# A change to a kernel

A Trainium2 kernel in raw Bass. Each change is traced through the code before it is run; then its result is given, and at the end why.

## The inputs

From the reference program:

~~~python
D_MODEL = 1024
BATCH = 1
SEQ = 256
DEPTH = 2
N_A_LAYERS = DEPTH // 2
N_B_LAYERS = DEPTH - N_A_LAYERS
HEAD_DIM = 64
MIX_WIDTH = D_MODEL
MAIN_WIDTH = 3 * MIX_WIDTH // 4
MEM_WIDTH = MIX_WIDTH // 4
CONV_CH = MAIN_WIDTH
CONV_K = 3
N_FOX_HEADS = MAIN_WIDTH // HEAD_DIM
FOX_WIDTH = N_FOX_HEADS * HEAD_DIM
N_MEM_HEADS = MEM_WIDTH // HEAD_DIM
N_MEM = 256
Q_BLOCK = 128
PEER_HEADS = 8
PEER_NKEYS = 128
PEER_N = PEER_NKEYS * PEER_NKEYS
PEER_DKEY = 256
PEER_HALF = PEER_DKEY // 2
PEER_TOPK = 16
PEER_CHUNK = 128
EPS = 1e-6
kernel_name = "yoco_shortconv_fox_memxattn_peer"
_drawn_inputs = setup_inputs
def setup_inputs(seed: int = 0) -> dict:
    key = jax.random.key(seed)
    ks = jax.random.split(key, 20)
    f32 = jnp.float32
    d = D_MODEL
    def nrm(k, shape, scale):
        return jax.random.normal(k, shape, f32) * scale
    def gain(k, shape):
        return 1.0 + 0.02 * jax.random.normal(k, shape, f32)
    return {
        "x": nrm(ks[0], (BATCH, SEQ, d), 1.0),
        "mem": nrm(ks[1], (BATCH, N_MEM, d), 1.0),
        "g_mix": gain(ks[2], (DEPTH, d)),
        "w_in_a": nrm(ks[3], (N_A_LAYERS, d, 3 * CONV_CH + MEM_WIDTH), d ** -0.5),
        "conv_w": nrm(ks[4], (N_A_LAYERS, CONV_K, CONV_CH), CONV_K ** -0.5),
        "w_in_b": nrm(ks[5], (N_B_LAYERS, d, FOX_WIDTH + MEM_WIDTH), d ** -0.5),
        "w_out": nrm(ks[6], (DEPTH, MIX_WIDTH, d), MIX_WIDTH ** -0.5),
        "g_mem": gain(ks[7], (DEPTH, d)),
        "w_mem_kv": nrm(ks[8], (DEPTH, d, 2 * MEM_WIDTH), d ** -0.5),
        "g_kv": gain(ks[9], (d,)),
        "w_kv": nrm(ks[10], (d, 2 * FOX_WIDTH + N_FOX_HEADS), d ** -0.5),
        "b_f": 2.0 + 0.1 * jax.random.normal(ks[11], (N_FOX_HEADS,), f32),
        "g_ffn": gain(ks[12], (DEPTH, d)),
        "peer_wq": nrm(ks[13], (DEPTH, d, PEER_HEADS * PEER_DKEY), d ** -0.5),
        "peer_keys": nrm(ks[14], (DEPTH, PEER_HEADS, 2, PEER_NKEYS, PEER_HALF), PEER_HALF ** -0.5),
        "peer_u": nrm(ks[15], (DEPTH, PEER_N, d), d ** -0.5),
        "peer_v": nrm(ks[16], (DEPTH, PEER_N, d), PEER_TOPK ** -0.5),
        "g_final": gain(ks[17], (d,)),
    }
def setup_inputs(seed=0):
    import zlib
    import numpy as np
    out = dict(_drawn_inputs(seed))
    spreads = {}
    factors = {'g_mem': 7.726, 'g_kv': 5.378, 'b_f': 4.577, 'g_final': 8.255, 'g_ffn': 3.56}
    for name, (base, spread) in spreads.items():
        noise = np.random.default_rng([zlib.crc32(name.encode()), seed]).standard_normal(out[name].shape)
        drawn = base * np.exp(spread * noise) if base else spread * noise
        out[name] = __import__('jax').numpy.asarray(drawn.astype(out[name].dtype))
    for name, factor in factors.items():
        out[name] = (out[name] * factor).astype(out[name].dtype)
    return out
~~~

## The kernel

This version passes the check below. Parts that the changes do not touch are left out, as marked.

~~~python
from contextlib import ExitStack
import concourse.bass as bass
from concourse import mybir
ALU = mybir.AluOpType
ACT = mybir.ActivationFunctionType
AX = mybir.AxisListType
F32 = mybir.dt.float32
U32 = mybir.dt.uint32
P = 128
D = 1024
KD = D // P
T = 256
NCH = T // P
DH = 64
CONV = 768
NB = CONV // P
NF = CONV // DH
CONV_K = 3
PC = 256
NPAIR = D // P
HEADS = 8
TOPK = 16
NKEY = 128
EPS = 1e-6
SCALE = DH ** -0.5
LOW = -3.0e38
G = 8
GROUPS = HEADS * TOPK // G
PHASES = 4
NT = 4
NT_START = 6
NW = 5
WARM_UP = 15
FOLDED = [7]
SUMMED = [s for s in range(G) if s not in FOLDED]
GP, GD = len(SUMMED), len(FOLDED)
LOOPED = GROUPS * PHASES - 2
LATE_FOLDED = {LOOPED: [1, 3, 5, 7], LOOPED + 1: [1, 3, 5, 6, 7]}
def folded(q):
    return LATE_FOLDED.get(q, FOLDED) if isinstance(q, int) else FOLDED
def summed(q):
    return [s for s in range(G) if s not in folded(q)]
def folds_before(q):
    late = range(LOOPED, q) if isinstance(q, int) else ()
    return (GD * LOOPED if late else GD * q) + sum(len(folded(n)) for n in late)
def sums_before(q):
    late = range(LOOPED, q) if isinstance(q, int) else ()
    return (GP * LOOPED if late else GP * q) + sum(len(summed(n)) for n in late)
ROUTE_PARTS = 2
def attention_pairs(ph):
    return list(range(NB, NPAIR)) if ph < 2 else list(range(NPAIR))
def make_schedule():
    def attn(ph, *ks):
        return [("attn", ph, k) for k in ks]
    def out(ph, *cols):
        return [("out", ph, i) for i in cols]
    def conv(c, *parts):
        return [("in", c, int(p[1]), p[0]) for p in parts]
    def rms(*step):
        return ("rms", step)
# ... lines 61 to 72 left out
    side = {(ph, g): [] for ph in range(PHASES) for g in range(GROUPS)}
# ... lines 74 to 88 left out
    for ph in (2, 3):
# ... lines 90 to 106 left out
    def queried(steps):
        return [x for s in steps for x in ([("query", *s[1:]), s] if s[0] == "route" else [s])]
# ... lines 109 to 111 left out
        for step in [s for s in side[key] if s[0] == "route" and s != ("route", 0, 1)]:
# ... lines 113 to 121 left out
def group_before(ph, g):
    return (ph, g - 1) if g else (ph - 1, GROUPS - 1)
PE_START, START, SIDE = make_schedule()
# ... lines 125 to 148 left out
        _, ph, k = step
# ... lines 150 to 159 left out
STEPS = PE_START + [s for ph in range(PHASES) for g in range(GROUPS) for s in SIDE[ph, g]]
TILES = [t for s in STEPS for t in step_tiles(s)]
TILE = {t: n for n, t in enumerate(TILES)}
def place_tiles():
    bank, turn, last = {}, {}, [-1] * NT_START
# ... lines 165 to 177 left out
        last[b] = n
# ... lines 179 to 182 left out
BANK, TURN, USES = place_tiles()
NOW = [("route", 0, 0), ("route", 0, 1)]
ROUTES = [s[1:] for s in STEPS if s[0] == "route"]
assert ROUTES == [s[1:] for s in STEPS if s[0] == "query"]
LAST_ROUTE = {ph: [r for r in ROUTES if r[0] == ph][-1] for ph in range(PHASES)}
# ... lines 188 to 200 left out
LAST_USE = {}
for _t in TILES:
    if piece_of(_t):
        LAST_USE[piece_of(_t)] = _t
HELD = [("c", 0), ("b", 0), ("u", 1), ("c", 1), ("b", 1), ("u", 2), ("c", 2), ("b", 2)]
GUEST = ("q", 0, 1)
PIECES = [p for p in LAST_USE if p not in HELD and p != GUEST]
PIECE = {t: n for n, t in enumerate(PIECES)}
for _n in range(NW, len(PIECES)):
    assert TILE[LAST_USE[PIECES[_n - NW]]] < min(TILE[t] for t in TILES if piece_of(t) == PIECES[_n])
def trunk(nc, x, mem, g_mix, w_in_a, conv_w, w_in_b, w_out, g_mem, w_mem_kv, g_kv, w_kv, b_f, g_ffn,
          peer_wq, peer_keys, peer_u, peer_v, g_final, out):
    u_rows = peer_u.rearrange("l n d -> (l n) d")
    v_rows = peer_v.rearrange("l n d -> (l n) d")
    NEXP = peer_u.shape[1]
# ... lines 216 to 221 left out
        w, col = {
            "mk": lambda: (w_mem_kv[key[1]], 0),
            "mv": lambda: (w_mem_kv[key[1]], PC),
            "u": lambda: (w_in_a[0], PC * key[1]),
            "c": lambda: (w_in_a[0], CONV + PC * key[1]),
            "b": lambda: (w_in_a[0], 2 * CONV + PC * key[1]),
# ... lines 228 to 235 left out
    with ExitStack() as ctx:
        def sb(name, shape, dt=F32):
            return ctx.enter_context(nc.sbuf_tensor(name, shape, dt))
        def sem(name):
            return ctx.enter_context(nc.semaphore(name))
        u_ring = sb("u_ring", [P, G, D])
        v_ring = sb("v_ring", [P, G, D])
        w_ring = sb("w_ring", [P, NW, KD * PC])
        xres = sb("xres", [P, NCH, D])
# ... lines 245 to 263 left out
        diag = sb("diag", [P, 2 * G, P])
        TAIL = CONV_K - 1
# ... lines 266 to 279 left out
        dots = sb("dots", [P, 2 * G])
        gelus = sb("gelus", [P, 2 * G])
        idx_all = sb("idx_all", [P, 2 * HEADS * TOPK], U32)
        gates = sb("gates", [P, 2, HEADS * TOPK])
# ... lines 284 to 299 left out
        GM, GMEM, GKV, CW = 0, 2 * KD, 4 * KD, 5 * KD
        NROW = CW + CONV_K * NB
        acc = ctx.enter_context(nc.psum_tensor("acc", [P, D], F32))
        xf = ctx.enter_context(nc.psum_tensor("xf", [P, D], F32))
        banks = [ctx.enter_context(nc.psum_tensor(f"tile{i}", [P, 512], F32)) for i in range(NT)]
# ... lines 305 to 312 left out
        u_landed = [sem(f"u_landed{i}") for i in range(G)]
        v_landed = [sem(f"v_landed{i}") for i in range(G)]
# ... lines 315 to 321 left out
        v_added = sem("v_added")
        v_folded = sem("v_folded")
        dot_done = sem("dot_done")
        gelu_done = sem("gelu_done")
        diag_made = sem("diag_made")
        acc_read = sem("acc_read")
# ... lines 328 to 338 left out
        gate_made = [sem(f"gate_made{i}") for i in range(2)]
# ... lines 340 to 343 left out
        act_done = sem("act_done")
        y_final = sem("y_final")
        out_stored = sem("out_stored")
        def bank(key):
            return banks[BANK[key]]
        def filled(eng, key):
            eng.wait_ge(tile_filled, TILE[key] + 1)
        def emptied(eng, key):
            eng.wait_ge(tile_emptied[BANK[key]], TURN[key] + 1)
        def empties(ins, key):
            ins.then_inc(tile_emptied[BANK[key]], 1)
        def piece(key):
            if key in HELD:
                n = HELD.index(key)
                ring = (u_ring, v_ring)[n // (G // 2)]
                at = 2 * (n % (G // 2))
                return ring[:, at:at + 2, :].rearrange("p a b -> p (a b)")
            if key == GUEST:
                return kv_buf[:, 0:KD * PC]
            return w_ring[:, PIECE[key] % NW, :]
        def piece_landed(eng, key):
            if key in HELD:
                eng.wait_ge(held_landed[HELD.index(key)], 16)
            elif key == GUEST:
                eng.wait_ge(guest_landed, 16)
            else:
                eng.wait_ge(w_landed[PIECE[key] % NW], 16 * (PIECE[key] // NW + 1))
        def heads_ready(ph, h):
            return HEADS * (ph // 2) + (HEADS if ph == 1 else h + 1)
        def rms_calls():
            n = {}
            for s in STEPS + [("final", 1)]:
                if s[0] == "rms":
                    n[s[1]] = len(n)
                elif s[0] == "final":
                    n[s] = len(n)
            return n
        RMS = rms_calls()
        XN = {}
# ... lines 383 to 389 left out
        XNPOS = {s: n for n, s in enumerate(XN)}
        PAIRS = [(ph, k) for ph in range(PHASES) for k in range(len(attention_pairs(ph)))]
        PAIR = {p: n for n, p in enumerate(PAIRS)}
        block = ctx.enter_context(nc.Block())
        @block.sync
        def _(sp):
            for c in range(NCH):
                sp.dma_start(xres[:, c, :], x[0, P * c:P * c + P, :]).then_inc(x_landed[c], 16)
            for at, src in ((GM, g_mix.rearrange("l (k p) -> (l k) p", p=P)),
                            (GMEM, g_mem.rearrange("l (k p) -> (l k) p", p=P)),
                            (GKV, g_kv.rearrange("(k p) -> k p", p=P)),
                            (CW, conv_w[0].rearrange("t (k p) -> (t k) p", p=P))):
                sp.dma_start(diag[at:at + src.shape[0], 0, :], src).then_inc(rows_landed, 16)
            def load_gain_row(src):
                sp.dma_start(gain_row[:, :], src.partition_broadcast(P)).then_inc(gain_row_landed, 16)
            for key in LAST_USE:
                src = weight_source(key)
                dst = piece(key).rearrange("p (a b) -> p a b", a=src.shape[1])
                if key in HELD:
                    sp.dma_start(dst, src).then_inc(held_landed[HELD.index(key)], 16)
                    continue
                if key == GUEST:
                    filled(sp, ("mv", 0))
                    sp.dma_start(dst, src).then_inc(guest_landed, 16)
                    continue
                n = PIECE[key]
                if n >= NW:
                    filled(sp, LAST_USE[PIECES[n - NW]])
                sp.dma_start(dst, src).then_inc(w_landed[n % NW], 16)
                if key == ("out", 0, 0):
                    load_gain_row(g_ffn[0])
                if key == ("mem", 1):
                    sp.dma_start(w_f[:, :, :], w_kv.rearrange("(k p) n -> p k n", p=P)[:, :, 2 * CONV:])\
                      .then_inc(wf_landed, 16)
                    sp.dma_start(b_f_row[:, :], b_f.partition_broadcast(P)).then_inc(wf_landed, 16)
                if key == ("q", 0, 4):
                    sp.wait_ge(xffn_made, 2)
                    load_gain_row(g_ffn[1])
            sp.wait_ge(xffn_made, PHASES)
            load_gain_row(g_final)
            for c in range(NCH):
                for n, half in enumerate((slice(0, D // 2), slice(D // 2, D))):
                    sp.wait_ge(y_final, 2 * c + n + 1)
                    sp.dma_start(out[0, P * c:P * c + P, half], xn[:, half]).then_inc(out_stored, 16)
            sp.wait_ge(out_stored, 32 * NCH)
        @block.gpsimd
        def _(pool):
            pool.memset(ident[:, :], 0.0).then_inc(consts_made, 1)
            pool.memset(tri8[:, :], -1.0 / SCALE).then_inc(consts_made, 1)
            pool.memset(causal[:, :], 0.0).then_inc(consts_made, 1)
            pool.iota(iota16[:, :], pattern=[[1, TOPK]], base=0, channel_multiplier=0,
                      allow_small_or_imprecise_dtypes=True).then_inc(consts_made, 1)
            pool.wait_ge(consts_made, 4)
            pool.affine_select(out=ident[:, :], in_=ident[:, :], compare_op=ALU.not_equal, fill=1.0, base=0,
                               pattern=[[-1, P]], channel_multiplier=1).then_inc(consts_made, 1)
            pool.affine_select(out=tri8[:, 0:P], in_=tri8[:, 0:P], compare_op=ALU.is_ge, fill=0.0, base=0,
                               pattern=[[1, P]], channel_multiplier=-1).then_inc(consts_made, 1)
            pool.affine_select(out=causal[:, :], in_=causal[:, :], compare_op=ALU.is_ge, fill=LOW, base=0,
                               pattern=[[-1, P]], channel_multiplier=1).then_inc(consts_made, 1)
            def gather(rows_, ring, q, s, landed):
                ph, g = divmod(q, GROUPS)
                col = (ph % 2) * P + G * g + s
                pool.indirect_dma_start(
                    ring[:, s, :], None, rows_[:, :],
                    bass.IndirectOffsetOnAxis(idx_all[:, col:col + 1], 0),
                    element_offset=(ph // 2) * NEXP * D).then_inc(landed[s], 16)
            def gather_u(q, s):
                ph, g = divmod(q, GROUPS)
                if s == 0:
                    pool.wait_ge(idx_made[ph % 2], heads_ready(ph, g // 2))
                if q:
                    pool.wait_ge(dot_done, G * (q - 1) + s + 1)
                else:
                    filled(pool, LAST_USE[HELD[s // 2]])
                gather(u_rows, u_ring, q, s, u_landed)
            def gather_v(q, s):
                if q == 0:
                    filled(pool, LAST_USE[HELD[(G + s) // 2]])
                elif s in folded(q - 1):
                    pool.wait_ge(v_folded, folds_before(q - 1) + folded(q - 1).index(s) + 1)
                else:
                    pool.wait_ge(v_added, sums_before(q - 1) + summed(q - 1).index(s) + 1)
                gather(v_rows, v_ring, q, s, v_landed)
            last = GROUPS * PHASES - 1
            for s in range(G):
                gather_u(0, s)
            for q in range(last):
                if q == last - 1:
                    for s in range(G):
                        gather_u(last, s)
                for s in range(G):
                    gather_v(q, s)
                    if q < last - 1:
                        gather_u(q + 1, s)
            for s in range(G):
                gather_v(last, s)
        @block.scalar
        def _(act):
            def group(q, par, ph, head):
                gate = gates[:, :, :].rearrange("p a n -> p (a n)")
                act.wait_ge(dot_done, G * q + G)
                act.wait_ge(gate_made[ph % 2], heads_ready(ph, head))
                if not (isinstance(q, int) and q < 2):
                    act.wait_ge(v_folded, folds_before(q - 1))
                act.activation(gelus[:, par * G:par * G + G], dots[:, par * G:par * G + G], ACT.Gelu)\
                   .then_inc(gelu_done, 1)
                act.wait_ge(gelu_done, q + 1)
                if not (isinstance(q, int) and q < 2):
                    act.wait_ge(v_added, sums_before(q - 1))
                col = (q % 32) * G if isinstance(q, int) else (q - 32) * G
                for s in range(G):
                    act.activation(gelus[:, par * G + s:par * G + s + 1], gelus[:, par * G + s:par * G + s + 1],
                                   ACT.Copy, scale=gate[:, col + s:col + s + 1]
                                   if isinstance(q, int) else gate[:, bass.ds(col + s, 1)])\
                       .then_inc(act_done, 1)
                act.wait_ge(act_done, G * q + G)
                for s in summed(q):
                    act.activation(diag[:, par * G + s, :], ident[:, :], ACT.Copy,
                                   scale=gelus[:, par * G + s:par * G + s + 1]).then_inc(diag_made, 1)
            def root(step):
                act.wait_ge(ms_made, RMS[step] + 1)
                act.activation(stat[:, 1:2], stat[:, 0:1], ACT.Sqrt).then_inc(rms_made, 1)
            def copy_tile(key, dst, src):
                filled(act, key)
                empties(act.activation(dst, src, ACT.Copy), key)
            def side(step):
# ... lines 516 to 548 left out
                elif kind == "forget":
                    act.wait_ge(fabs_made, step[1] + 1)
                    act.activation(fz[:, 2, :], fz[:, 1, :], ACT.Exp, scale=-1.0).then_inc(fexp_made, 1)
                elif kind == "qf":
                    _, c, i = step
# ... lines 554 to 593 left out
                elif kind == "query":
                    _, ph, h = step
                    filled(act, ("q", ph, h))
                    act.activation(q_rows[:, :], bank(("q", ph, h))[:, 0:PC], ACT.Copy).then_inc(q_copied, 1)
                elif kind == "route":
                    _, ph, h = step
# ... lines 600 to 603 left out
            def gate_exp(step):
                _, ph, h = step
                n = ROUTES.index((ph, h))
                act.wait_ge(best_made, n + 1)
                act.activation(gexp[:, :], best[:, :], ACT.Exp, bias=gstat[:, 0:1],
                               accum_out=gstat[:, 1:2]).then_inc(gexp_made, 1)
            def sides(steps):
                for step in steps:
                    side(step)
                for step in steps:
                    if step[0] == "route":
                        gate_exp(step)
# ... lines 616 to 620 left out
            for ph in range(PHASES - 1):
                for g in range(GROUPS):
                    group(GROUPS * ph + g, g % 2, ph, g // 2)
                    sides(SIDE[ph, g])
            base = GROUPS * (PHASES - 1)
            for g in range(2):
                group(base + g, g, PHASES - 1, 0)
                sides(SIDE[PHASES - 1, g])
            with act.Fori(1, GROUPS // 2 - 1) as i:
                for par in range(2):
                    group(i * 2 + (base + par), par, PHASES - 1, i)
            for q in (LOOPED, LOOPED + 1):
                group(q, q % 2, PHASES - 1, GROUPS // 2 - 1)
            root(("final", 1))
        @block.tensor
        def _(pe):
            order = iter(TILES)
            def take(key):
                assert next(order) == key, key
                if TURN[key]:
                    pe.wait_ge(tile_emptied[BANK[key]], TURN[key])
                return banks[BANK[key]]
            def same_bank(key):
                assert next(order) == key, key
                return bank(key)
            def done(ins):
                ins.then_inc(tile_filled, 1)
            def project(out_ap, lhs, rhs):
                for k in range(KD):
                    ins = pe.matmul(out_ap, lhs(k), rhs(k), start=(k == 0), stop=(k == KD - 1))
                return ins
            def columns_out(key, src, width):
                t = take(key)[:, 0:2 * width].rearrange("p (a b) -> p a b", a=2)
                w = piece(piece_of(key)).rearrange("p (k n) -> p k n", k=KD)
                piece_landed(pe, piece_of(key))
                for a in range(2):
                    ins = project(t[:, a, :], lambda k: w[:, k, P * a:P * a + P], src)
                done(ins)
            def tokens_out(key, src):
                t = take(key)
                w = piece(piece_of(key)).rearrange("p (k n) -> p k n", k=KD)
                piece_landed(pe, piece_of(key))
                done(project(t[:, 0:PC], src, lambda k: w[:, k, :]))
            def transposes(key, blocks):
                t = take(key)
                for i, b in enumerate(blocks):
                    ins = pe.transpose(t[:, P * i:P * i + P], b, ident[:, :])
                done(ins)
            def group(q, par, first=False):
                for n_, s in enumerate(summed(q)):
                    pe.wait_ge(diag_made, sums_before(q) + n_ + 1)
                    pe.wait_ge(v_landed[s], 16 * q + 16)
                    for n in range(2):
                        ins = pe.matmul(acc[:, 512 * n:512 * n + 512], diag[:, par * G + s, :],
                                        v_ring[:, s, 512 * n:512 * n + 512], start=(first and s == 0), stop=False,
                                        skip_group_check=True)
                    ins.then_inc(v_added, 1)
            def side(step):
                kind = step[0]
# ... lines 680 to 836 left out
            for ph in range(PHASES - 1):
                for g in range(GROUPS):
                    for step in SIDE[ph, g]:
                        side(step)
                    if g == 0 and ph:
                        pe.wait_ge(acc_read, ph)
                    group(GROUPS * ph + g, g % 2, first=(g == 0))
            base = GROUPS * (PHASES - 1)
            for g in range(2):
                for step in SIDE[PHASES - 1, g]:
                    side(step)
                if g == 0:
                    pe.wait_ge(acc_read, PHASES - 1)
                group(base + g, g, first=(g == 0))
            with pe.Fori(1, GROUPS // 2 - 1) as i:
                for par in range(2):
                    group(i * 2 + (base + par), par)
            for q in (LOOPED, LOOPED + 1):
                group(q, q % 2)
        @block.vector
        def _(dve):
            links = [0]
            def link(ins):
                settle(mark(ins))
            def mark(ins):
                ins.then_inc(dve_done, 1)
                links[0] += 1
                return links[0]
            def settle(at):
                dve.wait_ge(dve_done, at)
            def routes_of(steps):
                for step in steps:
                    if step[0] == "route" and step not in NOW:
                        yield from route(*step[1:])
            def group(q, par, ph, between=iter(()), q_first=False):
                if not (isinstance(q, int) and q < 2):
                    dve.wait_ge(gelu_done, q - 1)
                for s in range(G):
                    dve.wait_ge(u_landed[s], 16 * q + 16)
                    dve.tensor_tensor_reduce(u_ring[:, s, :], u_ring[:, s, :], xf[:, :], 1.0, 0.0,
                                             ALU.mult, ALU.add, dots[:, par * G + s:par * G + s + 1])\
                       .then_inc(dot_done, 1)
                    if s in FOLDED and not (isinstance(q, int) and (q == 0 or q > LOOPED)):
                        fold(q - 1, 1 - par, (ph - 1 if q_first else ph) % 2, s)
                    for _ in range(ROUTE_PARTS if s else 0):
                        next(between, None)
                for _ in between:
                    pass
            def place_row(ph):
                if ph:
                    dve.wait_ge(dot_done, G * GROUPS * ph)
                else:
                    for i in range(NT, NT_START):
                        dve.wait_ge(tile_emptied[i], USES[i])
                dve.tensor_copy(xf[:, :], xffn[:, ph % 2, :]).then_inc(xf_made, 1)
                dve.wait_ge(xf_made, ph + 1)
            def fold(q, par, c, s):
                row = xres[:, c, :]
                dve.wait_ge(act_done, G * q + G)
                dve.wait_ge(v_landed[s], 16 * q + 16)
                if not (isinstance(q, int) and q == 0):
                    dve.wait_ge(v_folded, folds_before(q) + folded(q).index(s))
                dve.scalar_tensor_tensor(out=row, in0=v_ring[:, s, :], scalar=gelus[:, par * G + s:par * G + s + 1],
                                         in1=row, op0=ALU.mult, op1=ALU.add).then_inc(v_folded, 1)
            def read_sum(ph):
                q = GROUPS * (ph + 1)
                dve.wait_ge(v_added, sums_before(q))
                row = xres[:, ph % 2, :]
                if ph < PHASES - 1:
                    dve.wait_ge(v_folded, folds_before(q))
                dve.tensor_tensor(row, acc[:, :], row, ALU.add).then_inc(acc_read, 1)
                dve.wait_ge(acc_read, ph + 1)
            def fold_late():
                for q in (LOOPED, LOOPED + 1):
                    for s in folded(q):
                        if (q, s) == (LOOPED + 1, 6):
                            dve.wait_ge(v_folded, folds_before(q) + folded(q).index(s))
                            read_sum(PHASES - 1)
                        fold(q, q % 2, 1, s)
                dve.wait_ge(v_folded, folds_before(LOOPED + 2))
            def inverse_rms(step, src, scratch):
                link(dve.tensor_tensor_reduce(scratch, src, src, 1.0, 0.0, ALU.mult, ALU.add, stat[:, 3:4]))
                dve.tensor_scalar(stat[:, 0:1], stat[:, 3:4], 1.0 / D, EPS, ALU.mult, ALU.add).then_inc(ms_made, 1)
                dve.wait_ge(rms_made, RMS[step] + 1)
                link(dve.reciprocal(stat[:, 2:3], stat[:, 1:2]))
            def normalize(step, src):
                n = XNPOS[step]
                if n:
                    filled(dve, list(XN.values())[n - 1])
                inverse_rms(step, src, xn[:, :])
                dve.tensor_scalar(xn[:, :], src, stat[:, 2:3], None, ALU.mult).then_inc(xn_made, 1)
            def gained(key, dst, col):
                t = bank(key)[:, :].rearrange("p (a b) -> p a b", a=4)
                return dve.tensor_tensor(dst, t, gainT[:, col:col + 4].unsqueeze(2).to_broadcast([P, 4, P]),
                                         ALU.mult)
            def start_norm(step):
# ... lines 933 to 942 left out
                elif kind == "ffn":
# ... lines 944 to 951 left out
                    dve.scalar_tensor_tensor(out=rows_, in0=xres[:, ph % 2, :], scalar=stat[:, 2:3],
                                             in1=gain_row[:, :], op0=ALU.mult, op1=ALU.mult).then_inc(xffn_made, 1)
                    dve.wait_ge(xffn_made, ph + 1)
            def side(step):
                kind = step[0]
                if kind == "consts":
                    dve.memset(conv_in[:, :, 0:TAIL], 0.0)
                    filled(dve, ("gains",))
                    empties(dve.tensor_copy(gainT[:, 0:NROW], bank(("gains",))[:, 0:NROW]), ("gains",))
                    emptied(dve, ("gains",))
                elif kind == "rms":
                    start_norm(step[1])
                elif kind == "xnorm":
                    c = step[1]
                    for i in range(2):
                        key = ("xT", c, i)
                        filled(dve, key)
                        empties(gained(key, hT[:, 4 * i:4 * i + 4, P * c:P * c + P], GM + 4 * i), key)
                elif kind == "mem_rows":
                    _, l, c = step
                    if l:
                        filled(dve, LAST_USE[GUEST])
                    for i in range(2):
                        key = ("mT", l, c, i)
                        filled(dve, key)
                        empties(gained(key, memT[:, 4 * i:4 * i + 4, P * c:P * c + P], GMEM + KD * l + 4 * i), key)
                elif kind == "norm":
                    c = step[1]
                    filled(dve, ("qf", 0, 3) if c else ("b", 1, NB // 2 - 1))
                    for i in range(2):
                        key = ("nT", c, i)
                        filled(dve, key)
                        gained(key, hT[:, 4 * i:4 * i + 4, 0:P], GKV + 4 * i)
                        empties(gained(key, hT[:, 4 * i:4 * i + 4, P:2 * P], GM + KD + 4 * i), key)
                elif kind == "in":
                    convolve(*step[1:])
                elif kind == "forget":
                    forget(step[1])
                elif kind == "attn":
                    if step[2] < len(attention_pairs(step[1])):
                        softmax(*step[1:])
                elif kind == "out":
                    _, ph, i = step
                    filled(dve, step)
                    part = xres[:, ph % 2, PC * i:PC * i + PC]
                    empties(dve.tensor_tensor(part, part, bank(step)[:, 0:PC], ALU.add), step)
                elif kind == "ffn":
                    ph = step[1]
                    if ph >= 2:
                        filled(dve, ("q", *LAST_ROUTE[ph - 2]))
                    for i in range(2):
                        key = ("fT", ph, i)
                        filled(dve, key)
                        empties(dve.tensor_copy(fT[:, ph % 2, 4 * i:4 * i + 4, :],
                                                bank(key)[:, :].rearrange("p (a b) -> p a b", a=4)), key)
                elif kind == "route" and step in NOW:
                    for _ in route(*step[1:]):
                        pass
                elif kind == "final":
                    finish(step[1])
# ... lines 1012 to 1097 left out
            def route(ph, h):
# ... lines 1099 to 1163 left out
                if ph >= 2:
                    for s in range(G):
                        dve.wait_ge(v_landed[s], 16 * GROUPS * (ph - 1))
                col = (ph % 2) * P + TOPK * h
                dve.scalar_tensor_tensor(out=idx_all[:, col:col + TOPK], in0=picked[:, 0, :], scalar=float(NKEY),
                                         in1=picked[:, 1, :], op0=ALU.mult, op1=ALU.add).then_inc(idx_made[ph % 2], 1)
                yield
                dve.wait_ge(gexp_made, n + 1)
# ... lines 1172 to 1174 left out
                if ph >= 2:
                    dve.wait_ge(act_done, G * GROUPS * (ph - 1))
                dve.tensor_scalar(gates[:, ph % 2, TOPK * h:TOPK * h + TOPK], gexp[:, :], gstat[:, 2:3], None,
                                  ALU.mult).then_inc(gate_made[ph % 2], 1)
            def finish(c):
                if c:
                    dve.wait_ge(out_stored, 32)
                else:
                    filled(dve, ("nT", 1, 1))
                inverse_rms(("final", c), xres[:, c, :], xn[:, :])
                dve.wait_ge(gain_row_landed, 48)
                for half in (slice(0, D // 2), slice(D // 2, D)):
                    dve.scalar_tensor_tensor(out=xn[:, half], in0=xres[:, c, half], scalar=stat[:, 2:3],
                                             in1=gain_row[:, half], op0=ALU.mult, op1=ALU.mult).then_inc(y_final, 1)
            dve.wait_ge(consts_made, 7)
            for step in START:
                side(step)
            for ph in range(PHASES - 1):
                place_row(ph)
                for g in range(GROUPS):
                    group(GROUPS * ph + g, g % 2, ph, routes_of(SIDE.get(group_before(ph, g), [])), g == 0)
                    if g == 0 and ph:
                        read_sum(ph - 1)
                    for step in SIDE[ph, g]:
                        side(step)
            last = PHASES - 1
            base = GROUPS * last
            place_row(last)
            for g in range(2):
                group(base + g, g, last, routes_of(SIDE[group_before(last, g)]), g == 0)
                if g == 0:
                    read_sum(last - 1)
                for step in SIDE[last, g]:
                    side(step)
            with dve.Fori(1, GROUPS // 2 - 1) as i:
                for par in range(2):
                    group(i * 2 + (base + par), par, last)
            for q in (LOOPED, LOOPED + 1):
                group(q, q % 2, last)
            fold_late()
            finish(1)
_INS = ["x", "mem", "g_mix", "w_in_a", "conv_w", "w_in_b", "w_out", "g_mem", "w_mem_kv", "g_kv", "w_kv", "b_f",
        "g_ffn", "peer_wq", "peer_keys", "peer_u", "peer_v", "g_final"]
def kernel(**inputs):
# ... lines 1219 to 1224 left out
    for name in _INS:
        a = _np.ascontiguousarray(inputs[name])
        arrays[f"in_{name}_dram"] = a
        args.append(nc.dram_tensor(f"in_{name}_dram", a.shape, _mybir.dt.from_np(a.dtype), kind="ExternalInput").ap())
    shape = inputs["x"].shape
    args.append(nc.dram_tensor("out_dram", shape, _mybir.dt.float32, kind="ExternalOutput").ap())
# ... lines 1231 to 1234 left out
~~~

## The check

Each version is built for the chip and then run in the instruction-level simulator with its race detector on. The run must end, and the outputs must be finite and agree with the reference within bounds. A version can fail by a data race, a semaphore race, a deadlock, NaN or inf, wrong values, a read of memory that it has not written, or a refusal by the build. The simulator fills memory that was never written with NaN and refuses most reads of bytes that still belong to an earlier tile.

## Change 1, to the kernel above

~~~diff
--- before.py
+++ after.py
@@ -32,20 +32,24 @@
 NW = 5
 WARM_UP = 15
 FOLDED = [7]
-SUMMED = [s for s in range(G) if s not in FOLDED]
-GP, GD = len(SUMMED), len(FOLDED)
-LOOPED = GROUPS * PHASES - 2
-LATE_FOLDED = {LOOPED: [1, 3, 5, 7], LOOPED + 1: [1, 3, 5, 6, 7]}
+NU, NV = 6, 10
+NQ = GROUPS * PHASES
+LAST2 = NQ - 2
+BUSY = [*range(0, 4), *range(GROUPS, GROUPS + 10), *range(2 * GROUPS, 2 * GROUPS + 10)]
+BUSY_FOLDED = [2, 5, 7]
+LATE_FOLDED = {LAST2: [1, 3, 5, 7], LAST2 + 1: [1, 3, 5, 6, 7]}
 def folded(q):
-    return LATE_FOLDED.get(q, FOLDED) if isinstance(q, int) else FOLDED
+    return BUSY_FOLDED if q in BUSY else LATE_FOLDED.get(q, FOLDED)
 def summed(q):
     return [s for s in range(G) if s not in folded(q)]
 def folds_before(q):
-    late = range(LOOPED, q) if isinstance(q, int) else ()
-    return (GD * LOOPED if late else GD * q) + sum(len(folded(n)) for n in late)
+    return sum(len(folded(n)) for n in range(q))
 def sums_before(q):
-    late = range(LOOPED, q) if isinstance(q, int) else ()
-    return (GP * LOOPED if late else GP * q) + sum(len(summed(n)) for n in late)
+    return sum(len(summed(n)) for n in range(q))
+def u_place(q, s):
+    return (G * q + s) % NU, 16 * ((G * q + s) // NU + 1)
+def v_place(q, s):
+    return (G * q + s) % NV, 16 * ((G * q + s) // NV + 1)
 ROUTE_PARTS = 2
 def attention_pairs(ph):
     return list(range(NB, NPAIR)) if ph < 2 else list(range(NPAIR))
@@ -238,8 +242,8 @@
             return ctx.enter_context(nc.sbuf_tensor(name, shape, dt))
         def sem(name):
             return ctx.enter_context(nc.semaphore(name))
-        u_ring = sb("u_ring", [P, G, D])
-        v_ring = sb("v_ring", [P, G, D])
+        u_ring = sb("u_ring", [P, NU, D])
+        v_ring = sb("v_ring", [P, NV, D])
         w_ring = sb("w_ring", [P, NW, KD * PC])
         xres = sb("xres", [P, NCH, D])
         xffn = sb("xffn", [P, 2, D])
@@ -310,8 +314,8 @@
         w_landed = [sem(f"w_landed{i}") for i in range(NW)]
         held_landed = [sem(f"held_landed{i}") for i in range(len(HELD))]
         guest_landed = sem("guest_landed")
-        u_landed = [sem(f"u_landed{i}") for i in range(G)]
-        v_landed = [sem(f"v_landed{i}") for i in range(G)]
+        u_landed = [sem(f"u_landed{i}") for i in range(NU)]
+        v_landed = [sem(f"v_landed{i}") for i in range(NV)]
         consts_made = sem("consts_made")
         tile_filled = sem("tile_filled")
         tile_emptied = [sem(f"tile_emptied{i}") for i in range(NT_START)]
@@ -355,8 +359,7 @@
         def piece(key):
             if key in HELD:
                 n = HELD.index(key)
-                ring = (u_ring, v_ring)[n // (G // 2)]
-                at = 2 * (n % (G // 2))
+                ring, at = (u_ring, 2 * n) if 2 * n < NU else (v_ring, 2 * n - NU)
                 return ring[:, at:at + 2, :].rearrange("p a b -> p (a b)")
             if key == GUEST:
                 return kv_buf[:, 0:KD * PC]
@@ -446,62 +449,69 @@
                                pattern=[[1, P]], channel_multiplier=-1).then_inc(consts_made, 1)
             pool.affine_select(out=causal[:, :], in_=causal[:, :], compare_op=ALU.is_ge, fill=LOW, base=0,
                                pattern=[[-1, P]], channel_multiplier=1).then_inc(consts_made, 1)
-            def gather(rows_, ring, q, s, landed):
+            def gather(rows_, row, q, s, landed):
                 ph, g = divmod(q, GROUPS)
                 col = (ph % 2) * P + G * g + s
                 pool.indirect_dma_start(
-                    ring[:, s, :], None, rows_[:, :],
+                    row, None, rows_[:, :],
                     bass.IndirectOffsetOnAxis(idx_all[:, col:col + 1], 0),
-                    element_offset=(ph // 2) * NEXP * D).then_inc(landed[s], 16)
-            def gather_u(q, s):
+                    element_offset=(ph // 2) * NEXP * D).then_inc(landed, 16)
+            def gather_u(n):
+                q, s = divmod(n, G)
                 ph, g = divmod(q, GROUPS)
                 if s == 0:
                     pool.wait_ge(idx_made[ph % 2], heads_ready(ph, g // 2))
-                if q:
-                    pool.wait_ge(dot_done, G * (q - 1) + s + 1)
+                if n >= NU:
+                    pool.wait_ge(dot_done, n - NU + 1)
                 else:
-                    filled(pool, LAST_USE[HELD[s // 2]])
-                gather(u_rows, u_ring, q, s, u_landed)
-            def gather_v(q, s):
-                if q == 0:
-                    filled(pool, LAST_USE[HELD[(G + s) // 2]])
-                elif s in folded(q - 1):
-                    pool.wait_ge(v_folded, folds_before(q - 1) + folded(q - 1).index(s) + 1)
+                    filled(pool, LAST_USE[HELD[n // 2]])
+                gather(u_rows, u_ring[:, n % NU, :], q, s, u_landed[n % NU])
+            def gather_v(n):
+                q, s = divmod(n, G)
+                if n < NV:
+                    filled(pool, LAST_USE[HELD[(NU + n) // 2]])
                 else:
-                    pool.wait_ge(v_added, sums_before(q - 1) + summed(q - 1).index(s) + 1)
-                gather(v_rows, v_ring, q, s, v_landed)
-            last = GROUPS * PHASES - 1
-            for s in range(G):
-                gather_u(0, s)
-            for q in range(last):
-                if q == last - 1:
-                    for s in range(G):
-                        gather_u(last, s)
-                for s in range(G):
-                    gather_v(q, s)
-                    if q < last - 1:
-                        gather_u(q + 1, s)
-            for s in range(G):
-                gather_v(last, s)
+                    qq, ss = divmod(n - NV, G)
+                    if ss in folded(qq):
+                        pool.wait_ge(v_folded, folds_before(qq) + folded(qq).index(ss) + 1)
+                    else:
+                        pool.wait_ge(v_added, sums_before(qq) + summed(qq).index(ss) + 1)
+                gather(v_rows, v_ring[:, n % NV, :], q, s, v_landed[n % NV])
+            early = G - NU
+            total = G * NQ
+            for n in range(NU):
+                gather_u(n)
+            for n in range(early):
+                gather_v(n)
+            for n in range(NU, NU + 2 * early):
+                gather_u(n)
+            for n in range(early, total - 2 * G):
+                gather_v(n)
+                gather_u(n + G)
+            for n in range(total - G, total - early):
+                gather_u(n)
+            for n in range(early):
+                gather_v(total - 2 * G + n)
+                gather_u(total - early + n)
+            for n in range(total - 2 * G + early, total):
+                gather_v(n)
         @block.scalar
         def _(act):
-            def group(q, par, ph, head):
-                gate = gates[:, :, :].rearrange("p a n -> p (a n)")
+            def group(q):
+                ph, g = divmod(q, GROUPS)
+                par = q % 2
                 act.wait_ge(dot_done, G * q + G)
-                act.wait_ge(gate_made[ph % 2], heads_ready(ph, head))
-                if not (isinstance(q, int) and q < 2):
+                act.wait_ge(gate_made[ph % 2], heads_ready(ph, g // 2))
+                if q >= 2:
                     act.wait_ge(v_folded, folds_before(q - 1))
                 act.activation(gelus[:, par * G:par * G + G], dots[:, par * G:par * G + G], ACT.Gelu)\
                    .then_inc(gelu_done, 1)
                 act.wait_ge(gelu_done, q + 1)
-                if not (isinstance(q, int) and q < 2):
+                if q >= 2:
                     act.wait_ge(v_added, sums_before(q - 1))
-                col = (q % 32) * G if isinstance(q, int) else (q - 32) * G
                 for s in range(G):
                     act.activation(gelus[:, par * G + s:par * G + s + 1], gelus[:, par * G + s:par * G + s + 1],
-                                   ACT.Copy, scale=gate[:, col + s:col + s + 1]
-                                   if isinstance(q, int) else gate[:, bass.ds(col + s, 1)])\
-                       .then_inc(act_done, 1)
+                                   ACT.Copy, scale=gates[:, ph % 2, G * g + s:G * g + s + 1]).then_inc(act_done, 1)
                 act.wait_ge(act_done, G * q + G)
                 for s in summed(q):
                     act.activation(diag[:, par * G + s, :], ident[:, :], ACT.Copy,
@@ -618,19 +628,9 @@
             act.wait_ge(table_loaded, 1)
             for step in START:
                 sides([step])
-            for ph in range(PHASES - 1):
-                for g in range(GROUPS):
-                    group(GROUPS * ph + g, g % 2, ph, g // 2)
-                    sides(SIDE[ph, g])
-            base = GROUPS * (PHASES - 1)
-            for g in range(2):
-                group(base + g, g, PHASES - 1, 0)
-                sides(SIDE[PHASES - 1, g])
-            with act.Fori(1, GROUPS // 2 - 1) as i:
-                for par in range(2):
-                    group(i * 2 + (base + par), par, PHASES - 1, i)
-            for q in (LOOPED, LOOPED + 1):
-                group(q, q % 2, PHASES - 1, GROUPS // 2 - 1)
+            for q in range(NQ):
+                group(q)
+                sides(SIDE[divmod(q, GROUPS)])
             root(("final", 1))
         @block.tensor
         def _(pe):
@@ -666,14 +666,15 @@
                 for i, b in enumerate(blocks):
                     ins = pe.transpose(t[:, P * i:P * i + P], b, ident[:, :])
                 done(ins)
-            def group(q, par, first=False):
+            def group(q):
                 for n_, s in enumerate(summed(q)):
                     pe.wait_ge(diag_made, sums_before(q) + n_ + 1)
-                    pe.wait_ge(v_landed[s], 16 * q + 16)
+                    at, landed = v_place(q, s)
+                    pe.wait_ge(v_landed[at], landed)
                     for n in range(2):
-                        ins = pe.matmul(acc[:, 512 * n:512 * n + 512], diag[:, par * G + s, :],
-                                        v_ring[:, s, 512 * n:512 * n + 512], start=(first and s == 0), stop=False,
-                                        skip_group_check=True)
+                        ins = pe.matmul(acc[:, 512 * n:512 * n + 512], diag[:, (q % 2) * G + s, :],
+                                        v_ring[:, at, 512 * n:512 * n + 512], start=(q % GROUPS == 0 and s == 0),
+                                        stop=False, skip_group_check=True)
                     ins.then_inc(v_added, 1)
             def side(step):
                 kind = step[0]
@@ -834,25 +835,13 @@
             pe.wait_ge(consts_made, 7)
             for step in PE_START:
                 side(step)
-            for ph in range(PHASES - 1):
-                for g in range(GROUPS):
-                    for step in SIDE[ph, g]:
-                        side(step)
-                    if g == 0 and ph:
-                        pe.wait_ge(acc_read, ph)
-                    group(GROUPS * ph + g, g % 2, first=(g == 0))
-            base = GROUPS * (PHASES - 1)
-            for g in range(2):
-                for step in SIDE[PHASES - 1, g]:
+            for q in range(NQ):
+                ph, g = divmod(q, GROUPS)
+                for step in SIDE[ph, g]:
                     side(step)
-                if g == 0:
-                    pe.wait_ge(acc_read, PHASES - 1)
-                group(base + g, g, first=(g == 0))
-            with pe.Fori(1, GROUPS // 2 - 1) as i:
-                for par in range(2):
-                    group(i * 2 + (base + par), par)
-            for q in (LOOPED, LOOPED + 1):
-                group(q, q % 2)
+                if g == 0 and ph:
+                    pe.wait_ge(acc_read, ph)
+                group(q)
         @block.vector
         def _(dve):
             links = [0]
@@ -868,16 +857,17 @@
                 for step in steps:
                     if step[0] == "route" and step not in NOW:
                         yield from route(*step[1:])
-            def group(q, par, ph, between=iter(()), q_first=False):
-                if not (isinstance(q, int) and q < 2):
+            def group(q, between):
+                if q >= 2:
                     dve.wait_ge(gelu_done, q - 1)
                 for s in range(G):
-                    dve.wait_ge(u_landed[s], 16 * q + 16)
-                    dve.tensor_tensor_reduce(u_ring[:, s, :], u_ring[:, s, :], xf[:, :], 1.0, 0.0,
-                                             ALU.mult, ALU.add, dots[:, par * G + s:par * G + s + 1])\
+                    at, landed = u_place(q, s)
+                    dve.wait_ge(u_landed[at], landed)
+                    dve.tensor_tensor_reduce(u_ring[:, at, :], u_ring[:, at, :], xf[:, :], 1.0, 0.0,
+                                             ALU.mult, ALU.add, dots[:, (q % 2) * G + s:(q % 2) * G + s + 1])\
                        .then_inc(dot_done, 1)
-                    if s in FOLDED and not (isinstance(q, int) and (q == 0 or q > LOOPED)):
-                        fold(q - 1, 1 - par, (ph - 1 if q_first else ph) % 2, s)
+                    if 0 < q <= LAST2 and s in folded(q - 1):
+                        fold(q - 1, s)
                     for _ in range(ROUTE_PARTS if s else 0):
                         next(between, None)
                 for _ in between:
@@ -890,13 +880,16 @@
                         dve.wait_ge(tile_emptied[i], USES[i])
                 dve.tensor_copy(xf[:, :], xffn[:, ph % 2, :]).then_inc(xf_made, 1)
                 dve.wait_ge(xf_made, ph + 1)
-            def fold(q, par, c, s):
-                row = xres[:, c, :]
+            def fold(q, s):
+                row = xres[:, (q // GROUPS) % 2, :]
+                at, landed = v_place(q, s)
                 dve.wait_ge(act_done, G * q + G)
-                dve.wait_ge(v_landed[s], 16 * q + 16)
-                if not (isinstance(q, int) and q == 0):
-                    dve.wait_ge(v_folded, folds_before(q) + folded(q).index(s))
-                dve.scalar_tensor_tensor(out=row, in0=v_ring[:, s, :], scalar=gelus[:, par * G + s:par * G + s + 1],
+                dve.wait_ge(v_landed[at], landed)
+                n = folds_before(q) + folded(q).index(s)
+                if n:
+                    dve.wait_ge(v_folded, n)
+                col = (q % 2) * G + s
+                dve.scalar_tensor_tensor(out=row, in0=v_ring[:, at, :], scalar=gelus[:, col:col + 1],
                                          in1=row, op0=ALU.mult, op1=ALU.add).then_inc(v_folded, 1)
             def read_sum(ph):
                 q = GROUPS * (ph + 1)
@@ -907,13 +900,13 @@
                 dve.tensor_tensor(row, acc[:, :], row, ALU.add).then_inc(acc_read, 1)
                 dve.wait_ge(acc_read, ph + 1)
             def fold_late():
-                for q in (LOOPED, LOOPED + 1):
+                for q in (LAST2, LAST2 + 1):
                     for s in folded(q):
-                        if (q, s) == (LOOPED + 1, 6):
+                        if (q, s) == (LAST2 + 1, 6):
                             dve.wait_ge(v_folded, folds_before(q) + folded(q).index(s))
                             read_sum(PHASES - 1)
-                        fold(q, q % 2, 1, s)
-                dve.wait_ge(v_folded, folds_before(LOOPED + 2))
+                        fold(q, s)
+                dve.wait_ge(v_folded, folds_before(NQ))
             def inverse_rms(step, src, scratch):
                 link(dve.tensor_tensor_reduce(scratch, src, src, 1.0, 0.0, ALU.mult, ALU.add, stat[:, 3:4]))
                 dve.tensor_scalar(stat[:, 0:1], stat[:, 3:4], 1.0 / D, EPS, ALU.mult, ALU.add).then_inc(ms_made, 1)
@@ -1162,8 +1155,10 @@
                 yield
                 settle(at)
                 if ph >= 2:
-                    for s in range(G):
-                        dve.wait_ge(v_landed[s], 16 * GROUPS * (ph - 1))
+                    gathered = G * GROUPS * (ph - 1)
+                    for n in range(gathered - NV, gathered):
+                        at, landed = v_place(*divmod(n, G))
+                        dve.wait_ge(v_landed[at], landed)
                 col = (ph % 2) * P + TOPK * h
                 dve.scalar_tensor_tensor(out=idx_all[:, col:col + TOPK], in0=picked[:, 0, :], scalar=float(NKEY),
                                          in1=picked[:, 1, :], op0=ALU.mult, op1=ALU.add).then_inc(idx_made[ph % 2], 1)
@@ -1189,28 +1184,15 @@
             dve.wait_ge(consts_made, 7)
             for step in START:
                 side(step)
-            for ph in range(PHASES - 1):
-                place_row(ph)
-                for g in range(GROUPS):
-                    group(GROUPS * ph + g, g % 2, ph, routes_of(SIDE.get(group_before(ph, g), [])), g == 0)
-                    if g == 0 and ph:
-                        read_sum(ph - 1)
-                    for step in SIDE[ph, g]:
-                        side(step)
-            last = PHASES - 1
-            base = GROUPS * last
-            place_row(last)
-            for g in range(2):
-                group(base + g, g, last, routes_of(SIDE[group_before(last, g)]), g == 0)
+            for q in range(NQ):
+                ph, g = divmod(q, GROUPS)
                 if g == 0:
-                    read_sum(last - 1)
-                for step in SIDE[last, g]:
+                    place_row(ph)
+                group(q, routes_of(SIDE.get(group_before(ph, g), [])))
+                if g == 0 and ph:
+                    read_sum(ph - 1)
+                for step in SIDE[ph, g]:
                     side(step)
-            with dve.Fori(1, GROUPS // 2 - 1) as i:
-                for par in range(2):
-                    group(i * 2 + (base + par), par, last)
-            for q in (LOOPED, LOOPED + 1):
-                group(q, q % 2, last)
             fold_late()
             finish(1)
 _INS = ["x", "mem", "g_mix", "w_in_a", "conv_w", "w_in_b", "w_out", "g_mem", "w_mem_kv", "g_kv", "w_kv", "b_f",
~~~

### Trace

1. Hunks in order.
 - Constants: `NU, NV = 6, 10`, `BUSY`, `LAST2`, and new `folded`, `folds_before`, `sums_before`, `u_place`, `v_place`.
 - Rings: `u_ring` becomes `[P, 6, D]` and `v_ring` `[P, 10, D]`; `u_landed` has 6 semaphores, `v_landed` 10.
 - `piece`: where the eight `HELD` weights sit.
 - Pool: gathers indexed by n = 8q + s, with a new order.
 - Scalar: `group(q)` unrolled, and `gates` indexed directly.
 - Tensor: `group(q)` uses `v_place`; loops unrolled.
 - Vector: `group`, `fold`, `fold_late`, the landed waits in `route`, and the main loop.

2. Space and semaphores. The rings held 8 + 8 rows and now hold 6 + 10 of the same row size, and 8 + 8 semaphores become 6 + 10. No growth.

3. `piece` against the first gathers. HELD 0, 1, 2 go to `u_ring` at 0, 2, 4; HELD 3 to 7 go to `v_ring` at 0, 2, 4, 6, 8. Each slice is 2 × 1024 = 2048 = `KD * PC`. `gather_u(n)` for n < 6 waits on `HELD[n // 2]`, which owns rows n. `gather_v(n)` for n < 10 waits on `HELD[(NU + n) // 2]`: n = 0 gives 3, n = 9 gives 7. Owners match rows.

4. Is every gather issued exactly once? With `early = 2` and `total = 512`: u 0..5, v 0..1, u 6..9, then pairs v n, u n+8 for n = 2..495 (u 10..503), then u 504..509, then v 496, u 510, v 497, u 511, then v 498..511. Both sets are complete, and each is in ascending order, so slots and counts agree with `u_place` and `v_place`: u 6 is slot 0 with value 32, and v 511 is slot 1 with value 16 × 52 = 832.

5. Can a ring row be overwritten early? `gather_u(n)` waits `dot_done` ≥ n − 5, meaning dot n − 6 has finished; it was the row's only reader and it also wrote the product in place. `gather_v(n)` waits for the consumer of n − 10. For n = 12 this is v 2 = (0, 2), folded, so `v_folded` ≥ 1; for n = 13 it is (0, 3), summed, with `sums_before(0)` + 2 + 1 = 3, as `summed(0)` is [0, 1, 3, 4, 6]. Folds and sums are issued in ascending (q, s), and each fold also waits for the one before. Because a consumer waits for its landing, a slot's semaphore never has two gathers in flight. The Trainium skill warns that sharing one between DMAs in flight makes intermediate counts ambiguous; that case is closed here.

6. Does the smaller u ring deadlock at the start? u 6..9 need dots 0..3, which need only u 0..3. The two v gathers before them need HELD 3, on which the old program also waited before completing group 0's u gathers. `HELD` 4 first gates v 2 and hence u 10; the old order gated u 8 on it. `HELD` 7 gates v 8 and so u 16; the old gated u 15. The dependency is no tighter than before.

7. A middle trip, with q = 17 and three folds. The vector engine folds (16, 2) after dot 138. This needs `act_done` ≥ 136 and v 130. v 130 is issued after u 137, which needs dot 131, already past. Scalar group 16 needs `folds_before(15)` and `sums_before(15)`, work of groups ≤ 14, whose folds finish in vector group 15. Generally u n+8 waits on dot n+2, and folds preceding that dot use v at most n − 7, already issued. No cycle appears.

8. Phase boundary q = 16. `fold(15, 7)` uses `xres` chunk (15 // 16) % 2 = 0. `read_sum(0)` then waits `sums_before(16)` and `folds_before(16)`; v 127 is issued after u 134, needing dot 128, which belongs to the finished group 16. PE waits `acc_read` ≥ 1 before group 16's first matmul. The start flag is set at `q % GROUPS == 0 and s == 0`, and s = 0 is summed in every list, so each phase opens both banks of `acc`.

9. Scalar reuse. Group q writes `gelus` parity q % 2, last read by folds of q − 2; `folds_before(q - 1)` covers them. `diag` of q − 2 is covered by `sums_before(q - 1)`. Dots are covered by `gelu_done` ≥ q − 1 in the vector group. `gates[:, ph % 2, G * g + s]` is the same address as the old flat `(q % 32) * G + s`. PE waits `diag_made` at `sums_before(q) + n_ + 1`, matching one increment per summed s.

10. `route` at ph = 2 rewrites indices of phase 0. It waits for n = 118..127, ten consecutive numbers, so each slot once. Earlier v gathers follow transitively: v n+10 is issued only after v n was consumed. The u gathers were awaited by the vector engine's own dots. Could this stall the gather of v 127? It needs dot 128; a phase-2 route placed in phase 1 comes after it. The placement lines are partly left out, but the old wait demanded the same gathers.

11. Tail. All u gathers are issued before v 498, so every dot can finish before `fold_late`. Group 62 folds (61, 7), and group 63 folds nothing, by `0 < q <= LAST2`. v 507 waits on v 497 = (62, 1), folded first in `fold_late` with v 497 already issued; v 511 waits on (62, 5). `read_sum(3)` before (63, 6) needs sums over v 504, 506, 508, whose gathers depend on v 494, 496, 498, all summed. Of the folds, `act` group 63 needs only `folds_before(62)`. No cycle.

12. Fold chain. The first fold has n = 0 and needs no wait; (0, 5) waits 1, (0, 7) waits 2. Thus the read-modify-write of `row` is ordered, as the Trainium skill requires for a same-engine read after write on the vector engine. Operands remain float32 SBUF with a [P, 1] scalar.

13. Unrolling. Side steps are now also visited for phase 3, g ≥ 2; `STEPS` already enumerates them, while the old engines emitted none there and tile order was still exact. Left-out lines of `make_schedule` hide the proof. Whether left-out lines name `LOOPED`, `GP` or `SUMMED` cannot be seen; all printed uses were replaced.

14. Weighing. No fault survives. The riskiest access is `gather_v` reusing a row after a fold, closed by `pool.wait_ge(v_folded, folds_before(qq) + folded(qq).index(ss) + 1)`. The forecast is that the version passes, with residual risk in a stall over left-out side steps.

Verdict before the run: it passes the check (chance of passing: 87 in 100).

### Result

The version deadlocked.

~~~text
DeadlockException: Deadlock detected!
simulate(): machine quiescent with 16 timeline(s) still parked — deadlock:
  Core 0: DVE waits for ACT, ACT waits for DVE.
  Core 0: DVE is stuck at I-11669 (Reciprocal, kernel.py:1167): gexp_made (Sem162) is 17 and must be >= 128. ACT I-5258 (Activation, kernel.py:618) would add 1, but ACT is stuck at it; 14 more instructions would add to it. What has yet to be added would bring it only to 32.
  Core 0: ACT is stuck at I-5258 (Activation, kernel.py:618): best_made (Sem161) is 17 and must be >= 18. DVE I-11708 (Max, kernel.py:1131) would add 1, but comes 31 instructions after I-11669, where DVE is stuck; 14 more instructions would add to it.
  Core 0: PL is stuck at I-2001 (RegisterMove, just before kernel.py:455): dot_done (Sem149) is 216 and must be >= 217. DVE I-13891 (ISA, kernel.py:866) would add 1, but comes 5 instructions after I-11669, where DVE is stuck; 295 more instructions would add to it.
  Core 0: PE is stuck at I-8298 (Matmult, kernel.py:778): pq_made (Sem145) is 18
~~~

## Trying a fix

The message puts DVE at the wait before a `Reciprocal`: `gexp_made` is 17, must be >= 128, and all outstanding increments bring it only to 32. That is `dve.wait_ge(gexp_made, n + 1)` in `route`, where n should be the route's place, 16 here. The new line `for n in range(gathered - NV, gathered):` rebinds that n. At ph = 2 `gathered` is 8 * 16 = 128, so n ends at 127 and the wait asks for 128. ACT has finished 17 exponentials and needs the 18th `best_made`, which DVE adds later; Pool needs dot 217 from DVE. The PE line is cut after `pq_made` is 18. A repair must keep n, and `at` too, which the same loop rebinds after `settle(at)`. Renaming in the loop covers every later use, including left-out ones. Other printed loops rebind no name needed afterwards.

~~~diff
--- before.py
+++ after.py
@@ -1157,7 +1157,7 @@
                 if ph >= 2:
                     gathered = G * GROUPS * (ph - 1)
-                    for n in range(gathered - NV, gathered):
-                        at, landed = v_place(*divmod(n, G))
-                        dve.wait_ge(v_landed[at], landed)
+                    for v_n in range(gathered - NV, gathered):
+                        v_at, v_count = v_place(*divmod(v_n, G))
+                        dve.wait_ge(v_landed[v_at], v_count)
                 col = (ph % 2) * P + TOPK * h
                 dve.scalar_tensor_tensor(out=idx_all[:, col:col + TOPK], in0=picked[:, 0, :], scalar=float(NKEY),
~~~

With n kept, the stuck route waits for `gexp_made` >= 17, which is already there, and the last route waits for 32, the total that the message allows. The ten landing waits keep their slots and counts. The rename adds no semaphore, space or instruction. The risk is a second fault hidden behind the stop at `dot_done` 216: the rest of phase 1, phases 2 and 3 and the tail have not yet run, and left-out side steps could still matter. Chance of passing: 90 in 100.

The patched version passed the check.

The run confirms that the rebound `n` was the fault and that nothing hidden behind it fails this check; the patched version was not run on a chip. The patch cures it and gives up nothing. "A repair must keep n, and `at` too" is shown only for n: no printed line of `route` after the loop reads `at`, and three lines there are left out. That the route's number is 16 rests on left-out lines, as `route` sets `n` there.

## Why change 1 failed

A Python loop inside a function binds its variable in the whole function, and a generator keeps that binding across `yield`, so a threshold built afterwards takes the loop's last value. Before the change, the loop at this place counted with `s`, which no printed later line of `route` reads.

A chip would hang too: by the code the count cannot be reached, and the Trainium skill's page on debugging hangs names unsatisfiable semaphore waits as a cause.

The trace in hindsight. Step 10 went wrong. It listed n = 118..127 as "ten consecutive numbers, so each slot once" and tested only which gathers the loop awaits and whether awaiting them could stall. It assumed that the loop's names were free in `route`. The kernel shows `dve.wait_ge(gexp_made, n + 1)` below the loop in the same function. Putting the last of those ten numbers into it gives 128, against one increment per route in `gate_exp`.

Step 6 has a smaller slip. In the old order `HELD` 7 first gates v (0, 6), followed at once by u 14, not u 15. The new order gates u 16, so its conclusion stands.

Steps 13 and 14 placed the remaining doubt in left-out lines and side steps, but the collision was in printed lines, so step 14's "No fault survives" was false. The patched version passed with the gather order and the waits of steps 4 to 9 as they stood.

To carry over. When a change binds a name, as a loop variable or by assignment, inside a Python function or generator that emits instructions, check each later read of that name in the function, and put the last value bound into any semaphore threshold built from it.
